# A change to a kernel

A Trainium2 kernel in raw Bass. Each change is traced through the code before it is run; then its result is given, and at the end why.

## The inputs

From the reference program:

~~~python
D_MODEL = 1024
BATCH = 1
SEQ = 256
DEPTH = 2
DEC_BATCH = 8
DEC_SEQ = 1
PAST_LEN = 2048
PAGE_SIZE = 128
D_POOL = D_MODEL // 2
N_POOL_GROUPS = 4
POOL_GROUP = D_POOL // N_POOL_GROUPS
POOL_WINDOWS = (2, 4, 8, 16)
POOL_BUF = max(POOL_WINDOWS) - 1
D_CONV = D_MODEL // 2
CONV_WIDTH = 31
CONV_BUF = CONV_WIDTH - 1
D_LRU = D_MODEL // 2
N_LRU_BLOCKS = 8
LRU_BLOCK = D_LRU // N_LRU_BLOCKS
LRU_CONV_WIDTH = 4
LRU_CONV_BUF = LRU_CONV_WIDTH - 1
LRU_C = 8.0
N_BRANCH = 3
IN_COLS = D_POOL + 2 * D_CONV + 2 * D_LRU + N_BRANCH * D_MODEL
D_FF = 2816
N_EXPERTS = 8
TOP_K = 2
D_EXPERT = 3584
N_DENSE = (DEPTH + 1) // 2
N_MOE = DEPTH // 2
ALPHA = (2.0 * DEPTH) ** 0.25
BETA = (8.0 * DEPTH) ** -0.25
LN_EPS = 1e-5
kernel_name = "hybrid_pool_conformer_rglru_decoder_step"
~~~

The reference program's inputs, by name, type and shape:

~~~text
x_prompt: float32 [1, 256, 1024]
x_sample: float32 [8, 1, 1024]
state_pool: float32 [2, 8, 15, 512]
state_conv: float32 [2, 8, 30, 512]
state_lru_conv: float32 [2, 8, 3, 512]
state_lru_h: float32 [2, 8, 512]
w_in: float32 [2, 1024, 5632]
b_gate: float32 [2, 3072]
w_pool: float32 [2, 4, 128, 128]
pool_scale: float32 [2, 512]
conv_w: float32 [2, 31, 512]
conv_b: float32 [2, 512]
conv_ln_g: float32 [2, 512]
conv_ln_b: float32 [2, 512]
lru_conv_w: float32 [2, 4, 512]
lru_conv_b: float32 [2, 512]
lru_wa: float32 [2, 8, 64, 64]
lru_ba: float32 [2, 512]
lru_wx: float32 [2, 8, 64, 64]
lru_bx: float32 [2, 512]
lru_lambda: float32 [2, 512]
w_br_pool: float32 [2, 512, 1024]
w_br_conv: float32 [2, 512, 1024]
w_br_lru: float32 [2, 512, 1024]
w_out: float32 [2, 1024, 1024]
ln1_g: float32 [2, 1024]
ln1_b: float32 [2, 1024]
ln2_g: float32 [2, 1024]
ln2_b: float32 [2, 1024]
ffn_w_gate: float32 [1, 1024, 2816]
ffn_w_up: float32 [1, 1024, 2816]
ffn_w_down: float32 [1, 2816, 1024]
moe_router: float32 [1, 1024, 8]
moe_w_gate: float32 [1, 8, 1024, 3584]
moe_w_up: float32 [1, 8, 1024, 3584]
moe_w_down: float32 [1, 8, 3584, 1024]
~~~

## The kernel

This version passes the check below. Parts that the changes do not touch are left out, as marked.

~~~python
from contextlib import ExitStack
import concourse.bass as bass
from concourse import mybir
P = 128
D = 1024
KT = D // P
TP, NS_ = 256, 8
T = TP + NS_
L = 2
C4 = 4
DB = C4 * P
CW, LW, PW = 31, 4, 16
WINDOWS = (2, 4, 8, 16)
D_FF, D_EX, NE = 2816, 3584, 8
ALPHA = (2.0 * L) ** 0.25
EPS = 1e-5
WS = 64.0
# ... lines 18 to 21 left out
TWICE = 5
# ... lines 23 to 26 left out
AHEAD = 5
AS_LANDED = (11,)
LOW_AT = [(5, 6), (7,), (9, 10), (11, 12), (13,), (), (15,), (17,), (19, 20), (21, 22), (), (24, 25),
          (26, 27, 28), (29,), (31, 32, 33, 34), ()]
# ... lines 31 to 36 stand in the diff
ALU = mybir.AluOpType
# ... lines 38 to 43 left out
C_ID, C_IO, C_TR, C_IC, C_IX, C_ALL = 0, P, P + CAP, 2 * P + CAP, 2 * P + CAP + 64, 2 * P + CAP + 72
IN_ORDER = [("glu", 2), ("val", 1), ("lru", 3), ("pool", 0), ("gelu", 4),
# ... lines 46 to 48 left out
MIX = 2 * len(IN_ORDER)
NF = D_FF // P
FG = [4] * (NF // 4) + ([NF % 4] if NF % 4 else [])
FFN = 4 * len(FG) + 2 * len(FG)
PRE = 2 * MIX + FFN
# ... lines 54 to 60 left out
BLOCKS = [[c for c in (b, b + 1) if c < NC] for b in range(0, NC, 2)]
# ... lines 62 to 78 left out
def split(n):
    return n - sum(as_landed(i) for i in range(min(n, PRE)))
def psum_plan():
    used = [0] * 8
    place = {}
    turn = [0]
    def put(name, bank=None):
        if bank is None:
            bank = turn[0] % 8
            turn[0] += 1
        place[name] = (bank, used[bank])
        used[bank] += 1
    for k in range(KT):
        put(("xT", k))
    for l in range(L):
        for s, what in enumerate(IN_ORDER):
# ... lines 95 to 122 left out
            if s == 6:
                for j in range(C4):
                    put(("pm", l, j))
            if s == 11:
                put(("cmean", l))
# ... lines 128 to 133 stand in the diff
                    put(("fg", g, j))
                for j in range(nf):
                    put(("fu", g, j))
            for h in range(2):
                put(("st_conv", 1, h))
            put(("st_pool", 1))
            put(("st_lru", 1))
            for j in range(KT):
# ... lines 142 to 154 stand in the diff
        put(("gath_lo", h), 1 + 2 * h)
# ... lines 156 to 160 left out
def first_visit(at):
    return isinstance(at[0], int) and at[0] == 0 and at[1] == 0
def trunk_kernel(nc, A, O):
    place, base = psum_plan()
    order = visit_order()
    with ExitStack() as ctx:
# ... lines 167 to 175 left out
        xh, xl = xhl[:, 0], xhl[:, 1]
# ... lines 177 to 184 left out
        def held(spec, **dims):
            n = 1
            for d in dims.values():
                n *= d
            held_at[0] += n
            return mixer_only[:, held_at[0] - n:held_at[0]].rearrange(spec, **dims)
# ... lines 191 to 198 left out
        sp4 = held("p (j l) -> p j l", j=C4, l=L)
        spt = held("p (i j l) -> p i j l", i=6, j=C4, l=L)
        sp8n = spt[:, 0]
# ... lines 202 to 207 stand in the diff
        iota = consts[:, C_IO:C_IO + CAP]
        tri = consts[:, C_TR:C_TR + P]
# ... lines 210 to 213 left out
        w_rt = sb("w_rt", [P, KT, NE])
        visits_i = sb("visits_i", [P, 1], I32)
        route = sb("route", [P, 10, 3, NE])
        route1 = sb("route1", [P, 8, 3])
        rank = sb("rank", [P, 3, NE])
# ... lines 219 to 221 left out
        order_i = sb("order_i", [P, NE], I32)
# ... lines 223 to 229 stand in the diff
        arena = sb("arena", [P, ARENA])
        at = [0]
        def carve(shape, dt=F32, start=None):
            n = 1
            for s in shape:
                n *= s
            words = n if dt == F32 else (n + 1) // 2
            o = at[0] if start is None else start
            at[0] = o + words
            assert at[0] <= ARENA
            v = arena[:, o:o + words]
            v = v.bitcast(dt)[:, 0:n] if dt != F32 else v
            if len(shape) == 2:
                v = v.rearrange("p (a b) -> p a b", a=shape[0])
            if len(shape) == 3:
                v = v.rearrange("p (a b c) -> p a b c", a=shape[0], b=shape[1])
            return v
# ... lines 247 to 253 left out
        at[0] = upool_at + C4 * (PW - 1 + TP)
# ... lines 255 to 292 left out
        zg_hi, zg_lo, mu_row, cd = [], [], [], []
# ... lines 294 to 299 left out
        xth = carve([3, D], F16, start=0)
        xtl = carve([3, D], F16)
        xgh = carve([KT, CAP], F16)
        xgl = carve([KT, CAP], F16)
        silu_at = at[0]
# ... lines 305 to 312 left out
        gsel = carve([3, 2], F16)
        tri16 = carve([P], F16)
        ones16 = carve([P], F16)
# ... lines 316 to 319 left out
        HOMES = [stage[:, (PRE + i) % SLOTS, :] for i in range(SLOTS)] + [
            mixer_only[:, 0:PIECE], mixer_only[:, PIECE:2 * PIECE], landing[:, 0, :], landing[:, 1, :],
            xhl.rearrange("p i k t -> p (i k t)").bitcast(F32)[:, 0:PIECE], scratch[:, 0:PIECE],
# ... lines 323 to 328 stand in the diff
        names = """ld_pard ld_first ld_x ld_const ld_par ld_state ld_small out_dma kept_dma y_out hi_done lo_done part_used
            x_hi x_split zeroed rows_zeroed dve gates_zeroed xc_ready xw_ready cw_ready prod_ready prod_used tanh_ready root_ready h_ready
            hg_ready br_hi bp_hi br_ready wsum_ready pooled_ready conv_done csq_done cv_ready silu_ready merge_done
# ... lines 332 to 338 stand in the diff
        bank_free = [sem(f"bank_free{i}") for i in range(8)]
        def bank(name):
            return ps[:, place[name][0], :]
        def filled(eng, name):
            b, k = place[name]
            eng.wait_ge(bank_full[b], k + 1)
        def empty(eng, name):
            b, k = place[name]
            if k:
                eng.wait_ge(bank_free[b], k)
        def read_out(eng, name):
            b, k = place[name]
            eng.wait_ge(bank_free[b], k + 1)
# ... lines 352 to 363 left out
        def free_of(name):
            return bank_free[place[name][0]]
        def full_of(name):
            return bank_full[place[name][0]]
# ... lines 368 to 378 left out
        def vec_d(name, l, d):
            r = 3 * L + VEC_D.index(name) * L + l
            return par_d[:, d, r:r + 1]
        def vec_all(name, l):
            r = 3 * L + VEC_D.index(name) * L + l
            return par_d[:, :, r:r + 1]
# ... lines 385 to 415 left out
        def wh(slot, k, c0, c1, width=512):
            return w_hi[:, slot, k * width + c0:k * width + c1]
        def wl(slot, k, c0, c1, width=512):
# ... lines 419 to 422 left out
            def did(self, ins):
                self.n += 1
                ins.then_inc(self.sem, 1)
                return self.n
            def after(self, n):
                self.eng.wait_ge(self.sem, n)
            def then(self, ins):
                self.after(self.did(ins))
# ... lines 431 to 497 left out
        BN, MU, VAR, STD, RSTD, SHIFT = slice(0, 12), slice(12, 13), slice(13, 14), slice(14, 15), slice(15, 16), slice(16, 17)
# ... lines 499 to 504 left out
        def _(sp):
# ... lines 506 to 535 left out
            def new_home(m):
# ... lines 537 to 540 left out
                elif m == 9:
                    sp.wait_ge(S["out_dma"], 16 * 8 * L)
                elif m == 10:
                    filled(sp, ("mix", L - 1, 15, 3))
                elif m == 11:
                    filled(sp, ("msq", 2))
# ... lines 547 to 556 stand in the diff
            sp.wait_ge(S["visits_ready"], 1)
            nr = sp.value_load(visits_i[0:1, 0:1], min_val=1, max_val=ROUNDS)
            with sp.If(nr > 1):
# ... lines 560 to 575 left out
        def _(pool):
# ... lines 577 to 579 left out
            def states(l):
# ... lines 581 to 586 left out
                pool.dma_start(lru_rows[l][0:NS_ * (LW - 1), :],
                               A["state_lru_conv"][l].rearrange("b r n -> (b r) n")).then_inc(S["ld_state"], 16)
                pool.dma_start(lru_rows[l][24:24 + NS_, :], A["state_lru_h"][l]).then_inc(S["ld_state"], 16)
            pool.wait_ge(stage_full[1], 16)
            states(0)
            for v in range(NE):
# ... lines 593 to 598 stand in the diff
            def small(l):
                pool.dma_start(w_pool[:, :, :], A["w_pool"][l].rearrange("g c d -> c g d")).then_inc(S["ld_small"], 16)
                for w, t in ((A["lru_wa"], w_a), (A["lru_wx"], w_x)):
                    for h in range(2):
                        pool.dma_start(t[64 * h:64 * h + 64, :, 64 * h:64 * h + 64],
# ... lines 604 to 610 stand in the diff
                    src, w = upool[:, j, :], 1
                    while w < WINDOWS[j]:
                        dst = wsum[:, 0 if (WINDOWS[j] // w).bit_length() % 2 else j, :]
                        lo_ = 2 * w - 1
                        i = G.tensor_tensor(dst[:, lo_:E_], src[:, lo_:E_], src[:, lo_ - w:E_ - w], ALU.add)
                        src, w = dst, 2 * w
# ... lines 617 to 621 left out
            def norm(q, tiles, l, g):
                for j in range(1, NSUM):
                    pool.wait_ge(S["zsq_ready"], q * KT + j + 1)
                    if j > 1:
                        pool.wait_ge(S["zadd"], q * (NSUM - 1) + j - 1)
                    G.tensor_tensor(zsqsum, zsq[:, 0, :] if j == 1 else zsqsum, zsq[:, j, :],
                                    ALU.add).then_inc(S["zadd"], 1)
                if q < 2:
                    pool.wait_ge(S["x_split"], (q + 1) * KT)
                    for j in range(KT):
                        nc.gpsimd.tensor_scalar(x[:, j, :], z[:, j, :], 1.0, vec_d(g, l, j), ALU.mult,
                                                ALU.add).then_inc(S["x_pool"], 1)
            for l in range(L):
# ... lines 635 to 653 left out
                read_out(pool, ("so", l))
                for dst, r0, r1 in ((O["conv_p"][l, 0], 0, 30), (O["pool_p"][l, 0], 30, 45), (O["lconv_p"][l, 0], 45, 48),
                                    (O["h_p"][l], 48, 49), (O["conv_s"][l, :, CW - 2, :], 49, 57),
# ... lines 657 to 670 stand in the diff
                    pool.dma_start(w_rt[:, :, :], A["moe_router"][0].rearrange("(k p) n -> p k n", p=P)
                                   ).then_inc(S["ld_small"], 16)
                    norm(1, [("fd", j) for j in range(KT)], l, "ln2_b")
# ... lines 674 to 692 left out
        def _(pe):
# ... lines 694 to 748 left out
            def keep_busy(out, n):
                for _ in range(n):
                    mm(out, ident16[:, :], spare_rows, start=True, stop=True, skip_group_check=True)
            def stats(q, tiles):
                mean, msq = ("mean", q), ("msq", q)
                empty(pe, mean)
                empty(pe, msq)
                last = KT - 1
                pe.wait_ge(S["zsum_ready"], (q + 1) * (NSUM - 1))
                mm(bank(mean)[:, 0:T], ones_d[:, :], zsum, start=True, stop=False, skip_group_check=True)
                read_out(pe, tiles[last])
                mm(bank(mean)[:, 0:T], ones_d[:, :], z[:, last, :], start=False, stop=True, skip_group_check=True
                   ).then_inc(full_of(mean), 1)
                pe.wait_ge(S["zadd"], (q + 1) * (NSUM - 1))
                mm(bank(msq)[:, 0:T], ones_d[:, :], zsqsum, start=True, stop=False, skip_group_check=True)
                pe.wait_ge(S["zsq_ready"], (q + 1) * KT)
                mm(bank(msq)[:, 0:T], ones_d[:, :], zsq[:, last, :], start=False, stop=True, skip_group_check=True
                   ).then_inc(full_of(msq), 1)
# ... lines 767 to 799 left out
            for l in range(L):
                b0 = mixer_piece(l)
                for s, what in enumerate(IN_ORDER):
# ... lines 803 to 869 left out
                    if s == 11:
                        pe.wait_ge(S["cw_ready"], l + 1)
                        for nm, src in (("cmean", conv), ("csq", conv_sq)):
# ... lines 873 to 880 left out
                            t.then_inc(full_of((nm, l)), 1)
                    if s == 13:
                        pe.wait_ge(S["packed"], 8 * (l + 1))
                        empty(pe, ("so", l))
                        for j in range(C4):
# ... lines 886 to 894 stand in the diff
                        for nm in ("fg", "fu"):
                            for half in range(2):
                                pe.wait_ge(S["lo_done"], split(n + 1))
# ... lines 898 to 908 left out
                    for half in range(2):
                        for g, nf in enumerate(FG):
                            pe.wait_ge(S["lo_done"], split(n + 1))
                            pe.wait_ge(S["f_split"], 4 * g + nf)
                            for j in range(4):
# ... lines 914 to 921 left out
                                if g == len(FG) - 1:
                                    t.then_inc(full_of(name), 1)
                            if g < len(FG) - 1:
                                t.then_inc(S["part_used"], 1)
# ... lines 926 to 958 stand in the diff
            pe.wait_ge(S["mask_ready"], 1)
            rk = bank("ranks")
# ... lines 961 to 1131 left out
        def _(act):
            fn = nc.scalar.activation
            def hi(n):
                if as_landed(n):
                    return
                tiles, width = pre_piece(n)[1:]
                act.wait_ge(*landed(n))
                if n >= SLOTS:
                    piece_done(act, n - SLOTS)
                if is_gate_up(n):
                    fn(paired(w_hi, n), as_loaded(n), ACT.Copy, scale=WS).then_inc(S["hi_done"], 1)
                else:
                    fn(w_hi[:, n % SLOTS, 0:tiles * width], home(n)[:, 0:tiles * width], ACT.Copy,
                       scale=WS).then_inc(S["hi_done"], 1)
            def norm(q, mean, l, g, b, piece):
                filled(act, mean)
                fn(stat[:, 0, :], bank(mean)[:, 0:T], ACT.Square).then_inc(S["m2_ready"], 1)
                if q in FOLDED:
                    fn(mu_row[q], bank(mean)[:, 0:T], ACT.Copy).then_inc(free_of(mean), 1)
                act.wait_ge(S["var_ready"], q + 1)
                fn(stat[:, 2, :], stat[:, 1, :], ACT.Sqrt).then_inc(S["std_ready"], 1)
# ... lines 1153 to 1166 stand in the diff
                for i, name in enumerate((g, b)):
                    t = fn(zg_hi[q][:, :, T + i:T + i + 1], vec_all(name, 0), ACT.Copy)
                t.then_inc(S["zg_part"], 1)
# ... lines 1170 to 1244 left out
            for l in range(L):
                b0 = mixer_piece(l)
                for s, what in enumerate(IN_ORDER):
# ... lines 1248 to 1347 left out
                    if s == 11:
# ... lines 1349 to 1352 left out
                        for j in range(C4):
                            act.wait_ge(S["cv_ready"], l * C4 + j + 1)
                            fn(conv_sq[:, j, :], conv[:, j, :], ACT.Silu, bias=vec("conv_ln_b", l, j),
                               scale=vec("conv_ln_g", l, j)).then_inc(S["silu_ready"], 1)
# ... lines 1357 to 1362 stand in the diff
                            fn(xh[:, d, :], merged[:, d, :], ACT.Copy).then_inc(S["mg_hi"], 1)
                        n = ("so", l)
                        filled(act, n)
# ... lines 1366 to 1371 stand in the diff
                            read_out(act, ("mix", l, s, j))
# ... lines 1373 to 1380 stand in the diff
                        if g == 0 and 0 in FOLDED:
# ... lines 1382 to 1386 left out
                        for j in range(0 if g == 0 and 0 in FOLDED else nf):
# ... lines 1388 to 1390 left out
                            fn(silu_d[:, j, :], bank(("fg", g, j))[:, 0:T], ACT.Silu,
                               scale=1 / WS).then_inc(free_of(("fg", g, j)), 1)
# ... lines 1393 to 1400 left out
                    for half in range(2):
# ... lines 1402 to 1407 left out
                        for j in range(4 * half, 4 * half + 4):
                            read_out(act, ("fd", j))
                            if j == 0:
                                gain_columns(1, "ln2_g", "ln2_b")
# ... lines 1412 to 1428 stand in the diff
                    fn(xgh[:, 4 * h:4 * h + 4, 0:cap], ps[:, 6 + h, 0:4 * cap].rearrange("p (k c) -> p k c", k=4),
                       ACT.Copy).then_inc(bank_free[6 + h], 1)
# ... lines 1431 to 1436 stand in the diff
                       scale=gate_slot[0:cap, 0:1]).then_inc(S[("y_hi", "y_hi_b")[h]], 1)
# ... lines 1438 to 1519 left out
        def _(dve):
            V = nc.vector
            own = Steps(dve, S["dve"])
            def lo(n):
                if as_landed(n):
                    return
                tiles, width = pre_piece(n)[1:]
                sl = n % SLOTS
                dve.wait_ge(S["hi_done"], split(n + 1))
                if is_gate_up(n):
                    V.scalar_tensor_tensor(paired(w_lo, n), as_loaded(n), WS, paired(w_hi, n),
                                           ALU.mult, ALU.subtract).then_inc(S["lo_done"], 1)
                else:
                    V.scalar_tensor_tensor(w_lo[:, sl, 0:tiles * width], home(n)[:, 0:tiles * width], WS,
                                           w_hi[:, sl, 0:tiles * width], ALU.mult, ALU.subtract).then_inc(S["lo_done"], 1)
            def norm(q, mean, msq, scale, l, g, bias):
# ... lines 1536 to 1558 left out
                dve.wait_ge(S["std_ready"], q + 1)
                own.then(V.reciprocal(stat[:, 0, :], stat[:, 2, :]))
                for j in range(KT):
                    if j == KT - 1 and q not in FOLDED:
# ... lines 1563 to 1580 stand in the diff
            def add_sum(q, j):
# ... lines 1582 to 1586 left out
            def x_lo(q, l, bias, j):
                dve.wait_ge(S["x_hi"], (q + 1) * KT + j + 1)
                V.scalar_tensor_tensor(xl[:, j, :], z[:, j, :], vec_d(bias, l, j), xh[:, j, :], ALU.add,
                                       ALU.subtract).then_inc(S["x_split"], 1)
# ... lines 1591 to 1610 left out
                    V.tensor_tensor(out[:, j, :], out[:, j, :], stat[:, 0, :], ALU.mult).then_inc(S["fix_ready"], 1)
# ... lines 1612 to 1648 left out
            for l in range(L):
# ... lines 1650 to 1712 left out
                for s, what in enumerate(IN_ORDER):
# ... lines 1714 to 1829 left out
                    if s == 11:
# ... lines 1831 to 1849 left out
                        for j in range(C4):
                            dve.wait_ge(S["br_hi"], (2 * l + 1) * C4 + j + 1)
                            V.tensor_tensor(brl[:, j, :], conv_sq[:, j, :], brh[:, j, :],
# ... lines 1853 to 1858 stand in the diff
                            d = what[1] * 4 + j
# ... lines 1860 to 1862 left out
                            V.scalar_tensor_tensor(z[:, d, :], x[:, d, :], WS * ALPHA, bank(name)[:, 0:T], ALU.mult,
                                                   ALU.add).then_inc(free_of(name), 1)
                            add_up(2 * l, d, name)
                            if l == 0 and d:
# ... lines 1867 to 1876 stand in the diff
                        normed_sums(0, [("fg", 0, j) for j in range(4)], silu_d)
                    n = MIX
# ... lines 1879 to 1899 left out
                    for half in range(2):
# ... lines 1901 to 1904 left out
                        for j in range(4 * half, 4 * half + 4):
# ... lines 1906 to 1908 left out
                            V.scalar_tensor_tensor(z[:, j, :], x[:, j, :], WS * ALPHA, bank(name)[:, 0:T], ALU.mult,
                                                   ALU.add).then_inc(free_of(name), 1)
                            add_up(1, j, name)
                            if j:
                                gained_lo(1, j - 1, "ln2_g", "ln2_b")
# ... lines 1914 to 1930 stand in the diff
                own.then(V.tensor_tensor(route[:, 8], src, m.unsqueeze(2).to_broadcast(big), ALU.is_equal))
                own.then(V.tensor_tensor(route[:, 8], route[:, 8], idx_w.unsqueeze(1).to_broadcast(big), ALU.mult))
# ... lines 1933 to 1935 left out
            largest(lg, route[:, 2], route1[:, 0, :])
# ... lines 1937 to 1943 stand in the diff
                    wait(dve, "gath_lo", h, b)
                    V.tensor_copy(xgl[:, 4 * h:4 * h + 4, 0:cap], ps[:, b, 0:4 * cap].rearrange("p (k c) -> p k c", k=4)
                                  ).then_inc(bank_free[b], 1)
            def token_lo(i, h):
# ... lines 1948 to 1955 stand in the diff
            rk = bank("ranks")
            own.did(V.tensor_tensor(route[:, 9, 0:2, :], rk[:, 0:2 * NE].rearrange("p (i e) -> p i e", i=2),
# ... lines 1958 to 1965 left out
            dve.wait_ge(S["rows_zeroed"], 2)
# ... lines 1967 to 1972 stand in the diff
            V.tensor_scalar(rank_v[:, :, 0:1], rank[:, :, 0:1], float(CAPS[0]), None, ALU.subtract
                            ).then_inc(S["rank_next"], 1)
            V.tensor_scalar(count[:, 0, :], rk[:, 3 * NE:4 * NE], float(D), None, ALU.mult
                            ).then_inc(free_of("ranks"), 1)
# ... lines 1977 to 2037 left out
            def y_lo(at):
                cap = CAPS[(at[1] - 1) % NE]
                for h in range(2):
                    dve.wait_ge(S[("y_hi", "y_hi_b")[h]], so_far(at, 1, 0))
# ... lines 2042 to 2049 stand in the diff
                V.tensor_tensor(z[:, ds, :], z[:, ds, :], ps[:, 4:8, 0:T], ALU.add).then_inc(bank_free[4], 1)
            def lo_v(at, m):
                n = PRE + at[1] * VISIT + m
                dve.wait_ge(S["hi_done"], so_far((at[0], 0), VISIT, split(n + 1)))
# ... lines 2054 to 2059 left out
            def visit(at):
                cap = CAPS[at[1] % NE]
                for q in range(VISIT):
# ... lines 2063 to 2087 left out
                    if kind == "u" and part == n_pieces(blk) - 1:
# ... lines 2089 to 2091 left out
                        V.tensor_tensor(hl[:, hs, 0:4 * cap], h_e[:, 0:len(cs), 0:4 * cap], hh[:, hs, 0:4 * cap],
# ... lines 2093 to 2098 stand in the diff
                select((at[0], at[1] + 1))
# ... lines 2100 to 2178 left out
def kernel(**inputs):
# ... lines 2180 to 2184 left out
    for name in _INS:
        arrays[f"in_{name}"] = np.ascontiguousarray(inputs[name])
        ins[name] = nc.dram_tensor(f"in_{name}", arrays[f"in_{name}"].shape, F32, kind="ExternalInput").ap()
    arrays["in_consts"] = constants()
    ins["consts"] = nc.dram_tensor("in_consts", (P, C_ALL), F32, kind="ExternalInput").ap()
# ... lines 2190 to 2194 left out
~~~

## The check

Each version is built for the chip and then run in the instruction-level simulator with its race detector on. The run must end, and the outputs must be finite and agree with the reference within bounds. A version can fail by a data race, a semaphore race, a deadlock, NaN or inf, wrong values, a read of memory that it has not written, or a refusal by the build. The simulator fills memory that was never written with NaN and refuses most reads of bytes that still belong to an earlier tile. The race detector takes semaphore waits and drains, with what follows from them, as order. Queue order serves between TensorE's matmuls and transposes, except in the row-tile case below; on another engine it does not order a compute instruction's write after an earlier compute instruction's read, whatever the distance. It also counts as data races, when nothing orders them, two engines on one PSUM bank and 32-partition quadrant, reads included; two matmuls from different row tiles of one tiling mode into one bank and quadrant; and two Pool instructions in which different Q7 cores both read or both write the same 16 partitions, the cores being counted from each operand's start partition. A wait on an engine's compute instruction covers its earlier compute instructions. Most reads of SBUF or PSUM bytes last written under another tensor's name are refused, padding included.

## Change 1, to the kernel above

~~~diff
--- before.py
+++ after.py
@@ -31,6 +31,7 @@
 LOW_LATER = {1: 8, 5: 14, 6: 16, 7: 18, 10: 23, 13: 30}
 LOW_LAST = (35, 36)
 FOLDED = (0, 1)
+ROWS = 97
 F32 = mybir.dt.float32
 F16 = mybir.dt.float16
 I32 = mybir.dt.int32
@@ -128,6 +129,9 @@
                 put(("csq", l))
             if s == 13:
                 put(("so", l))
+                if l:
+                    put(("cd",))
+                    turn[0] += 3
         if l == 0:
             for g, nf in enumerate(FG):
                 for j in range(nf):
@@ -142,13 +146,12 @@
                 put(("fd", j))
             put(("mean", 1))
             put(("msq", 1))
-    put("logits_t", 2)
-    for i, bank in enumerate((6, 7, 3)):
+    for i, bank in enumerate((6, 7, 0)):
         put(("xtok", i, 0), bank)
-    for i, bank in enumerate((4, 5, 0)):
+    put("logits", 1)
+    for i, bank in enumerate((2, 3, 4)):
         put(("xtok", i, 1), bank)
-    put("logits", 1)
-    put("ranks", 2)
+    put("ranks", 5)
     for h in range(2):
         put(("gath_hi", h), 6 + h)
     for h in range(2):
@@ -202,6 +205,7 @@
         ones_d = held("p (a d) -> p a d", a=1, d=P)[:, 0]
         ones_b = held("p (a d) -> p a d", a=1, d=P)[:, 0]
         stat = held("p (i t) -> p i t", i=3, t=T)
+        row_mask = held("p (a d) -> p a d", a=1, d=2)[:, 0]
         assert held_at[0] <= 3 * PIECE
         consts = sb("consts", [P, C_ALL])
         ident = consts[:, C_ID:C_ID + P]
@@ -223,7 +227,6 @@
         gate_split = sb("gate_split", [P, 3, NE, 2], F16)
         gate_slot = sb("gate_slot", [P, 1])
         ident16 = sb("ident16", [P, P], F16)
-        logit_rows = stat[0:NE, 1, :]
         spare_rows = consts[:, 0:2 * P].bitcast(F16)
         NORM_IDLE = 19
         ARENA = 13008
@@ -323,6 +326,16 @@
             x.rearrange("p k t -> p (k t)")[:, 0:PIECE], mixer_only[:, 2 * PIECE:]]
         assert len(HOMES) == RING
         y_rows = carve([3, D], start=silu_at)
+        s_rows = carve([T], F16, start=silu_at)
+        cd_rows = carve([NE + 1], F16)
+        rs_tok = carve([3])
+        assert at[0] <= silu_at + D
+        gb_land = carve([D], start=silu_at + D)
+        gb_rows = carve([D], F16)
+        gb_cols = carve([KT, ROWS])
+        mu_all, std_all = carve([T]), carve([T])
+        gain_z, bias_z = carve([KT]), carve([KT])
+        assert at[0] <= silu_at + 4 * D
         GAIN_HOME = 2
         gain_bias = HOMES[GAIN_HOME].rearrange("p (i d) -> p i d", i=2)
         ps = ctx.enter_context(nc.psum_tensor("ps", [P, 8, 512], F32))
@@ -332,7 +345,7 @@
             mg_ready mg_hi mg_split packed zsq_ready m2_ready var_ready std_ready nz_ready norm_ready
             f_hi f_split gd_ready gs_ready mask_ready visits_ready sp_abs sp_exp sp_done x_pool zadd zsum_ready ld_x2 pool
             xt_hi order_ready caps_set tri_ready gsel_ready onehot_ready rank_next e_hi e_split y_hi y_hi_b cm2_ready cvar_ready cstd_ready
-            zg_part zg_split mu_saved cd_ready fix_ready act_ready z_start ld_gain var_tok std_tok shift_tok plain_tok gained_s rows_done_p rows_done_s""".split()
+            zg_part zg_split mu_saved cd_ready fix_ready act_ready masked gb_ld gb_hi gb_lo gb_ready cols_ready cd_hi cd_lo cd_rows_ready s_zero s_hi s_split zg_rows rs_ready gain_ready z_norm mu_kept z_start ld_gain var_tok std_tok shift_tok plain_tok gained_s rows_done_p rows_done_s""".split()
         S = {n: sem(n) for n in names}
         stage_full = [sem(f"stage_full{i}") for i in range(RING)]
         bank_full = [sem(f"bank_full{i}") for i in range(8)]
@@ -547,10 +560,11 @@
                 elif 12 <= m < 11 + TWICE:
                     sp.wait_ge(S["lo_done"], split(PRE + m - 12 + 1))
                 elif m == 11 + TWICE:
+                    sp.wait_ge(S["std_ready"], 3)
+                    sp.wait_ge(S["gain_ready"], 2)
+                elif m == 12 + TWICE:
                     filled(sp, "logits")
-                elif m == 12 + TWICE:
                     filled(sp, ("xtok", 2, 1))
-                    sp.wait_ge(S["z_start"], KT)
                 elif m == 13 + TWICE:
                     sp.wait_ge(S["lo_done"], split(PRE + TWICE))
             visits(0, True)
@@ -593,6 +607,14 @@
                 for i in range(2):
                     nc.gpsimd.memset(cap_v[:, i, v:v + 1], (i + 1.0) * CAPS[v]).then_inc(S["caps_set"], 1)
                 nc.gpsimd.memset(cap_v[:, 2, v:v + 1], PLACES[v] - 1.0).then_inc(S["caps_set"], 1)
+            G = nc.gpsimd
+            G.memset(row_mask[:], 0.0).then_inc(S["masked"], 1)
+            pool.wait_ge(S["masked"], 1)
+            for a, b in ((0, 2), (32, 33), (64, 66), (96, 97)):
+                G.memset(row_mask[a:b, 0:1], 1.0).then_inc(S["masked"], 1)
+            for a in (64, 96):
+                G.memset(row_mask[a:a + 1, 1:2], 1.0).then_inc(S["masked"], 1)
+            pool.wait_ge(S["masked"], 7)
             nc.gpsimd.memset(w_a[:], 0.0).then_inc(S["gates_zeroed"], 1)
             nc.gpsimd.memset(w_x[:], 0.0).then_inc(S["gates_zeroed"], 1)
             pool.wait_ge(S["gates_zeroed"], 2)
@@ -604,7 +626,6 @@
                                        w[l].rearrange("(j h) c d -> h c j d", h=2)[h]).then_inc(S["ld_small"], 16)
             small(0)
             own = Steps(pool, S["pool"])
-            G = nc.gpsimd
             def pool_windows():
                 E_ = PW - 1 + TP
                 for j in reversed(range(C4)):
@@ -657,14 +678,29 @@
                                     (O["pool_s"][l, :, PW - 2, :], 57, 65), (O["lconv_s"][l, :, LW - 2, :], 65, 73),
                                     (O["h_s"][l], 73, 81)):
                     pool.dma_start(dst, so_out[r0:r1, :]).then_inc(S["out_dma"], 16)
+                if l == 1:
+                    for a, b, name in ((0, 64, "ln1_g"), (64, ROWS, "ln1_b")):
+                        pool.dma_start(gb_land[a:b, :], A[name][1, :].partition_broadcast(b - a)).then_inc(S["gb_ld"], 16)
+                    G.memset(s_rows[0:ROWS, :], 0.0).then_inc(S["s_zero"], 1)
+                    for t, name in ((gain_z, "ln1_g"), (bias_z, "ln1_b")):
+                        G.tensor_scalar(t.unsqueeze(2), vec_all(name, 1), WS * ALPHA, 0.0, ALU.mult, ALU.add
+                                        ).then_inc(S["gain_ready"], 1)
+                    pool.wait_ge(S["mg_split"], 2 * KT)
+                    for what in (xtl[:, 2, :], xth[:, 2, :]):
+                        G.memset(what, 0.0).then_inc(S["rows_zeroed"], 1)
+                    pool.wait_ge(S["gb_hi"], 1)
+                    pool.wait_ge(S["gain_ready"], 2)
+                    pool.wait_ge(S["rows_zeroed"], 2)
+                    G.tensor_tensor(gb_rows[0:2, :], gb_land[0:2, :], gb_rows[0:2, :], ALU.subtract).then_inc(S["gb_lo"], 1)
+                    pool.wait_ge(S["gb_lo"], 1)
+                    G.tensor_tensor(gb_rows[64:66, :], gb_land[64:66, :], gb_rows[64:66, :], ALU.subtract
+                                    ).then_inc(S["gb_lo"], 1)
+                    pool.wait_ge(S["gb_lo"], 2)
                 norm(2 * l, [("mix", l, 14 + j // 4, j % 4) for j in range(KT)], l, "ln1_b")
                 if l == 1:
-                    pool.wait_ge(S["nz_ready"], 3 * KT)
-                    for what in (xtl[:, 2, :], xth[:, 2, :]):
-                        G.memset(what, 0.0).then_inc(S["rows_zeroed"], 1)
                     for j in range(KT):
-                        pool.wait_ge(S["norm_ready"], j + 1)
-                        G.tensor_scalar(z[:, j, :], x[:, j, :], WS * ALPHA, 0.0, ALU.mult, ALU.add
+                        pool.wait_ge(S["z_norm"], j + 1)
+                        G.tensor_scalar(z[:, j, :], z[:, j, :], 1.0, bias_z[:, j:j + 1], ALU.mult, ALU.add
                                         ).then_inc(S["z_start"], 1)
                 if l == 0:
                     states(1)
@@ -886,9 +922,17 @@
                             t = nc.tensor.transpose(bank(("so", l))[0:81, j * P:(j + 1) * P], so[:, j, 0:81],
                                                     ident)
                         t.then_inc(full_of(("so", l)), 1)
+                        if l:
+                            pe.wait_ge(S["cols_ready"], 1)
+                            pe.wait_ge(S["ld_small"], 16 * 11)
+                            empty(pe, ("cd",))
+                            for k in range(KT):
+                                t = mm(bank(("cd",))[0:ROWS, 0:NE], gb_cols[:, k, :], w_rt[:, k, :], start=(k == 0),
+                                       stop=(k == KT - 1))
+                            t.then_inc(full_of(("cd",)), 1)
                 OUT = [("mix", l, 14 + j // 4, j % 4) for j in range(KT)]
-                if l or 0 not in FOLDED:
-                    stats(2 * l, OUT)
+                if l == 0 and 0 not in FOLDED:
+                    stats(0, OUT)
                 if l == 0:
                     n = MIX
                     for g, nf in enumerate(FG):
@@ -926,33 +970,46 @@
                             n += 1
                     if 1 not in FOLDED:
                         stats(1, FD)
-            pe.wait_ge(S["ld_small"], 16 * 11)
-            empty(pe, "logits_t")
-            keep_busy(bank("logits_t"), NORM_IDLE - 3)
-            for k in range(KT):
-                pe.wait_ge(S["norm_ready"], k + 1)
-                t = mm(bank("logits_t")[0:NE, 0:T], w_rt[:, k, :], x[:, k, :], start=(k == 0), stop=(k == KT - 1))
-            t.then_inc(full_of("logits_t"), 1)
             def token_rows(k):
                 for i in range(3):
                     n = P if i < 2 else NS_
                     name = ("xtok", i, k // 4)
                     if k % 4 == 0:
                         empty(pe, name)
-                    t = nc.tensor.transpose(bank(name)[0:n, k % 4 * P:(k % 4 + 1) * P], x[:, k, i * P:i * P + n], ident)
-                    if k % 4 == 3:
-                        t.then_inc(full_of(name), 1)
-            token_rows(0)
-            token_rows(1)
-            read_out(pe, "logits_t")
+                    mm(bank(name)[0:n, k % 4 * P:(k % 4 + 1) * P], x[:, k, i * P:i * P + n], ident, start=(k % 4 == 0),
+                       stop=False, skip_group_check=True)
+            for k in range(4):
+                pe.wait_ge(S["zg_rows"], k + 1)
+                token_rows(k)
+            stats(2, OUT)
+            pe.wait_ge(S["zg_rows"], KT)
             empty(pe, "logits")
+            lgt = bank("logits")
             for i in range(3):
                 n = P if i < 2 else NS_
-                t = nc.tensor.transpose(bank("logits")[0:n, i * NE:(i + 1) * NE], logit_rows[:, i * P:i * P + n],
-                                        ident[0:NE, 0:NE])
+                for k in range(KT):
+                    mm(lgt[0:n, i * NE:(i + 1) * NE], x[:, k, i * P:i * P + n], w_rt[:, k, :], start=(i + k == 0), stop=False,
+                       skip_group_check=True)
+            for k in range(4, KT):
+                token_rows(k)
+            pe.wait_ge(S["s_split"], 2)
+            pe.wait_ge(S["cd_rows_ready"], 1)
+            read_out(pe, ("cd",))
+            for i in range(3):
+                n = P if i < 2 else NS_
+                s_tok = s_rows[0:ROWS, i * P:i * P + n]
+                mm(lgt[0:n, 3 * NE + i:3 * NE + i + 1], s_tok, cd_rows[0:ROWS, NE:NE + 1], start=False, stop=True,
+                   skip_group_check=True)
+                t = mm(lgt[0:n, i * NE:(i + 1) * NE], s_tok, cd_rows[0:ROWS, 0:NE], start=False, stop=True,
+                       skip_group_check=True)
             t.then_inc(full_of("logits"), 1)
-            for k in range(2, KT):
-                token_rows(k)
+            pe.wait_ge(S["gb_ready"], 1)
+            for h in range(2):
+                for i in range(3):
+                    n = P if i < 2 else NS_
+                    name = ("xtok", i, h)
+                    mm(bank(name)[0:n, :], s_rows[0:ROWS, i * P:i * P + n], gb_rows[0:ROWS, h * 512:(h + 1) * 512],
+                       start=False, stop=True, skip_group_check=True).then_inc(full_of(name), 1)
             empty(pe, "ranks")
             keep_busy(bank("ranks"), 2)
             pe.wait_ge(S["tri_ready"], 2)
@@ -1153,14 +1210,41 @@
                 hi(piece)
                 for j in range(KT):
                     act.wait_ge(S["nz_ready"], q * KT + j + 1)
-                    if q < 2:
-                        fn(xh[:, j, :], z[:, j, :], ACT.Identity, bias=vec_d(b, l, j)).then_inc(S["x_hi"], 1)
-                    else:
-                        fn(x[:, j, :], z[:, j, :], ACT.Identity, bias=vec_d(b, l, j), scale=vec_d(g, l, j)
-                           ).then_inc(S["norm_ready"], 1)
-                if q == 2:
-                    fn(tri16, tri, ACT.Copy).then_inc(S["tri_ready"], 1)
-                    hi(PRE + AHEAD)
+                    fn(xh[:, j, :], z[:, j, :], ACT.Identity, bias=vec_d(b, l, j)).then_inc(S["x_hi"], 1)
+            def norm_by_token():
+                mean = ("mean", 2)
+                filled(act, mean)
+                fn(stat[:, 0, :], bank(mean)[:, 0:T], ACT.Square).then_inc(S["m2_ready"], 1)
+                act.wait_ge(S["s_zero"], 1)
+                fn(s_rows[0:33, :], bank(mean)[0:33, 0:T], ACT.Copy, scale=-1.0).then_inc(S["s_hi"], 1)
+                fn(mu_all, bank(mean)[:, 0:T], ACT.Copy).then_inc(free_of(mean), 1)
+                act.wait_ge(S["var_ready"], 3)
+                fn(std_all, stat[:, 1, :], ACT.Sqrt).then_inc(S["std_ready"], 1)
+                act.wait_ge(S["std_ready"], 3)
+                fn(s_rows[64:ROWS, :], std_all[64:ROWS, :], ACT.Copy).then_inc(S["s_hi"], 1)
+                act.wait_ge(S["gb_lo"], 2)
+                top_rows(gb_land, gb_rows, D, S["gb_ready"], (0, 64))
+                fn(tri16, tri, ACT.Copy).then_inc(S["tri_ready"], 1)
+                for h in range(2):
+                    for i in range(3):
+                        n = P if i < 2 else NS_
+                        if i == 2:
+                            act.wait_ge(S["rows_zeroed"], 2)
+                        if i + h == 0:
+                            act.wait_ge(S["rs_ready"], 1)
+                        name = ("xtok", i, h)
+                        filled(act, name)
+                        fn(xth[0:n, i, h * 512:(h + 1) * 512], bank(name)[0:n, :], ACT.Copy, scale=rs_tok[0:n, i:i + 1]
+                           ).then_inc(S["xt_hi"], 1)
+                act.wait_ge(S["gd_ready"], 1)
+                fn(route1[:, 4, :], route1[:, 3, :], ACT.Sigmoid)
+                fn(route1[:, 5, :], route1[:, 3, :], ACT.Sigmoid, scale=-1.0).then_inc(S["gs_ready"], 1)
+                for n in (PRE + AHEAD - 1, PRE + AHEAD):
+                    hi(n)
+            def top_rows(src, dst, width, done, rows=(0, 32, 64)):
+                for a in rows:
+                    t = fn(dst[a:a + 1, 0:width], src[a:a + 1, 0:width], ACT.Copy)
+                t.then_inc(done, 1)
             def gain_columns(q, g, b):
                 if q not in FOLDED:
                     return
@@ -1357,6 +1441,10 @@
                         for j in range(C4):
                             act.wait_ge(S["silu_ready"], l * C4 + j + 1)
                             fn(brh[:, j, :], conv_sq[:, j, :], ACT.Copy).then_inc(S["br_hi"], 1)
+                    if s == 12 and l:
+                        for a, b, name in ((0, 64, "ln1_g"), (64, ROWS, "ln1_b")):
+                            t = fn(gb_cols[:, :, a:b], vec_all(name, 1).to_broadcast([P, KT, b - a]), ACT.Copy)
+                        t.then_inc(S["cols_ready"], 1)
                     if s == 13:
                         for d in range(KT):
                             act.wait_ge(S["mg_ready"], l * KT + d + 1)
@@ -1366,6 +1454,15 @@
                         if l:
                             act.wait_ge(S["out_dma"], 16 * 8 * l)
                         fn(so_out[0:81, :], bank(n)[0:81, :], ACT.Copy).then_inc(free_of(n), 1)
+                        if l:
+                            filled(act, ("cd",))
+                            act.wait_ge(S["masked"], 7)
+                            fn(cd_rows[0:ROWS, 0:NE], bank(("cd",))[0:ROWS, 0:NE], ACT.Copy, scale=row_mask[0:ROWS, 0:1]
+                               ).then_inc(S["cd_hi"], 1)
+                            fn(cd_rows[0:ROWS, NE:NE + 1], row_mask[0:ROWS, 1:2], ACT.Copy).then_inc(S["cd_rows_ready"], 1)
+                            act.wait_ge(S["gb_ld"], 32)
+                            fn(gb_rows[0:ROWS, :], gb_land[0:ROWS, :], ACT.Copy, scale=row_mask[0:ROWS, 0:1]
+                               ).then_inc(S["gb_hi"], 1)
                     if kind == "out":
                         for j in range(4):
                             d = what[1] * 4 + j
@@ -1373,8 +1470,15 @@
                             fn(zsq[:, d, :], z[:, d, :], ACT.Square).then_inc(S["zsq_ready"], 1)
                             if l == 0:
                                 gained_hi(0, d, "ln1_g")
-                norm(2 * l, ("mean", 2 * l), l, "ln1_g", "ln1_b", b0 + MIX - 1 + AHEAD)
+                            else:
+                                fn(x[:, d, :], z[:, d, :], ACT.Copy, scale=vec_d("ln1_g", 1, d)).then_inc(S["zg_rows"], 1)
+                        if l and s == 14:
+                            act.wait_ge(S["cd_lo"], 1)
+                            top_rows(bank(("cd",)), cd_rows, NE, free_of(("cd",)))
+                if l:
+                    norm_by_token()
                 if l == 0:
+                    norm(0, ("mean", 0), 0, "ln1_g", "ln1_b", b0 + MIX - 1 + AHEAD)
                     n = MIX
                     f = 0
                     for g, nf in enumerate(FG):
@@ -1412,17 +1516,6 @@
                             fn(zsq[:, j, :], z[:, j, :], ACT.Square).then_inc(S["zsq_ready"], 1)
                             gained_hi(1, j, "ln2_g")
                     norm(1, ("mean", 1), 0, "ln2_g", "ln2_b", n - 1 + AHEAD)
-            for h in range(2):
-                for i in range(3):
-                    n = P if i < 2 else NS_
-                    if i == 2:
-                        act.wait_ge(S["rows_zeroed"], 2)
-                    name = ("xtok", i, h)
-                    filled(act, name)
-                    fn(xth[0:n, i, h * 512:(h + 1) * 512], bank(name)[0:n, :], ACT.Copy).then_inc(S["xt_hi"], 1)
-            act.wait_ge(S["gd_ready"], 1)
-            fn(route1[:, 4, :], route1[:, 3, :], ACT.Sigmoid)
-            fn(route1[:, 5, :], route1[:, 3, :], ACT.Sigmoid, scale=-1.0).then_inc(S["gs_ready"], 1)
             def gather_hi(cap, wait):
                 for h in range(2):
                     wait(act, "gath_hi", h, 6 + h)
@@ -1431,6 +1524,7 @@
             def y_hi(at):
                 cap = CAPS[(at[1] - 1) % NE]
                 act.wait_ge(*in_visit(bank_free, 7, at, -2))
+                act.wait_ge(S["z_start"], KT)
                 for h in range(2):
                     act.wait_ge(*in_visit(bank_full, 4 + h, at, -1))
                     fn(yh[0:cap, h * 512:(h + 1) * 512], ps[0:cap, 4 + h, :], ACT.Copy,
@@ -1563,18 +1657,47 @@
                         dve.wait_ge(*read[0])
                     elif j:
                         own.after(own.n)
-                    if q < 2:
-                        t = V.scalar_tensor_tensor(z[:, j, :], z[:, j, :], vec_d(g, l, j), stat[:, 0, :], ALU.mult,
-                                                   ALU.mult)
-                    else:
-                        t = V.tensor_tensor(z[:, j, :], z[:, j, :], stat[:, 0, :], ALU.mult)
-                    t.then_inc(S["nz_ready"], 1)
+                    V.scalar_tensor_tensor(z[:, j, :], z[:, j, :], vec_d(g, l, j), stat[:, 0, :], ALU.mult,
+                                           ALU.mult).then_inc(S["nz_ready"], 1)
                     if j < KT - 1:
                         centre(j + 1)
-                    if q < 2 and j:
+                    if j:
                         x_lo(q, l, bias, j - 1)
-                if q < 2:
-                    x_lo(q, l, bias, KT - 1)
+                x_lo(q, l, bias, KT - 1)
+            def norm_by_token():
+                mean, msq = ("mean", 2), ("msq", 2)
+                filled(dve, msq)
+                dve.wait_ge(S["m2_ready"], 3)
+                V.tensor_tensor(stat[:, 1, :], bank(msq)[:, 0:T], stat[:, 0, :], ALU.subtract).then_inc(free_of(msq), 1)
+                read_out(dve, msq)
+                V.tensor_scalar(stat[:, 1, :], stat[:, 1, :], 0.0, EPS * WS * WS, ALU.max, ALU.add).then_inc(S["var_ready"], 1)
+                dve.wait_ge(S["s_hi"], 1)
+                read_out(dve, mean)
+                V.scalar_tensor_tensor(s_rows[32:33, :], mu_all[32:33, :], -1.0, s_rows[32:33, :], ALU.mult, ALU.subtract
+                                       ).then_inc(S["s_split"], 1)
+                V.memset(gsel[:, :, :], 0.0).then_inc(S["e_split"], 1)
+                own.did(V.memset(route[:, 1], 0.0))
+                own.did(V.memset(rank[:, :, :], -1.0))
+                own.did(V.memset(rs_tok[:, :], 1.0))
+                V.memset(ones16, 1.0 / D).then_inc(S["tri_ready"], 1)
+                dve.wait_ge(S["s_hi"], 2)
+                V.tensor_tensor(s_rows[96:97, :], std_all[96:97, :], s_rows[96:97, :], ALU.subtract).then_inc(S["s_split"], 1)
+                own.after(own.n)
+                filled(dve, "logits")
+                lgt = bank("logits")
+                own.did(V.reciprocal(rs_tok[:, 0:2], lgt[:, 3 * NE:3 * NE + 2]))
+                V.reciprocal(rs_tok[0:NS_, 2:3], lgt[0:NS_, 3 * NE + 2:3 * NE + 3]).then_inc(S["rs_ready"], 1)
+                own.did(V.tensor_copy(lg[:, 0:2, :], lgt[:, 0:2 * NE].rearrange("p (i e) -> p i e", i=2)))
+                V.tensor_copy(lg[0:NS_, 2, :], lgt[0:NS_, 2 * NE:3 * NE]).then_inc(free_of("logits"), 1)
+                read_out(dve, "logits")
+                own.after(own.n)
+            def z_normed(j):
+                if j == 0:
+                    dve.wait_ge(S["gain_ready"], 2)
+                    own.then(V.reciprocal(std_all, std_all))
+                own.then(V.tensor_tensor(z[:, j, :], z[:, j, :], mu_all, ALU.subtract))
+                V.scalar_tensor_tensor(z[:, j, :], z[:, j, :], gain_z[:, j:j + 1], std_all, ALU.mult, ALU.mult
+                                       ).then_inc(S["z_norm"], 1)
             def add_up(q, j, name):
                 read_out(dve, name)
                 add_sum(q, j)
@@ -1853,6 +1976,10 @@
                                             ALU.subtract).then_inc(S["br_ready"], 1)
                     if s == 13:
                         merge(s, "mg_ready", merged_lo, b0 + LOW_LATER[s])
+                    if l and s == 14:
+                        dve.wait_ge(S["cd_hi"], 1)
+                        V.scalar_tensor_tensor(cd_rows[0:66, 0:NE], bank(("cd",))[0:66, 0:NE], row_mask[0:66, 0:1],
+                                               cd_rows[0:66, 0:NE], ALU.mult, ALU.subtract).then_inc(S["cd_lo"], 1)
                     if kind == "out":
                         for j in range(4):
                             name = ("mix", l, s, j)
@@ -1867,10 +1994,10 @@
                                 gained_lo(0, d - 1, "ln1_g", "ln1_b")
                 if l == 0:
                     gained_lo(0, KT - 1, "ln1_g", "ln1_b")
-                if l or 0 in FOLDED:
-                    lo(b0 + LOW_LAST[0])
-                norm(2 * l, ("mean", 2 * l), ("msq", 2 * l), WS, l, "ln1_g", "ln1_b")
                 if l == 0:
+                    if 0 in FOLDED:
+                        lo(b0 + LOW_LAST[0])
+                    norm(0, ("mean", 0), ("msq", 0), WS, 0, "ln1_g", "ln1_b")
                     for m in LOW_LAST[0 in FOLDED:]:
                         lo(m)
                     if 0 in FOLDED:
@@ -1914,17 +2041,8 @@
                     gained_lo(1, KT - 1, "ln2_g", "ln2_b")
                     norm(1, ("mean", 1), ("msq", 1), WS, 0, "ln2_g", "ln2_b")
                     lo(n - 1 + AHEAD)
-            V.memset(gsel[:, :, :], 0.0).then_inc(S["e_split"], 1)
             lg = route[:, 1]
-            own.then(V.memset(lg, 0.0))
-            own.did(V.memset(rank[:, :, :], -1.0))
-            V.memset(ones16, 1.0 / D).then_inc(S["tri_ready"], 1)
-            filled(dve, "logits_t")
-            V.tensor_copy(logit_rows, bank("logits_t")[0:NE, 0:T]).then_inc(free_of("logits_t"), 1)
-            filled(dve, "logits")
-            own.did(V.tensor_copy(lg[:, 0:2, :], bank("logits")[:, 0:2 * NE].rearrange("p (i e) -> p i e", i=2)))
-            V.tensor_copy(lg[0:NS_, 2, :], bank("logits")[0:NS_, 2 * NE:3 * NE]).then_inc(free_of("logits"), 1)
-            read_out(dve, "logits")
+            norm_by_token()
             big = [P, 3, NE]
             def largest(src, sel, m):
                 own.then(V.tensor_reduce(m, src, X, ALU.max))
@@ -1937,7 +2055,8 @@
             own.then(V.scalar_tensor_tensor(route[:, 3], route[:, 2], -1e30, lg, ALU.mult, ALU.add))
             largest(route[:, 3], route[:, 4], route1[:, 1, :])
             V.tensor_tensor(mask16, route[:, 2], route[:, 4], ALU.add).then_inc(S["mask_ready"], 1)
-            V.tensor_tensor(route1[:, 3, :], route1[:, 0, :], route1[:, 1, :], ALU.subtract).then_inc(S["gd_ready"], 1)
+            own.then(V.tensor_tensor(route1[:, 3, :], route1[:, 0, :], route1[:, 1, :], ALU.subtract))
+            V.tensor_tensor(route1[:, 3, :], route1[:, 3, :], rs_tok, ALU.mult).then_inc(S["gd_ready"], 1)
             def gather_lo(cap, wait):
                 for h in range(2):
                     b = 1 + 2 * h
@@ -1948,8 +2067,8 @@
                 name = ("xtok", i, h)
                 dve.wait_ge(S["xt_hi"], 3 * h + i + 1)
                 n = P if i < 2 else NS_
-                V.tensor_tensor(xtl[0:n, i, h * 512:(h + 1) * 512], bank(name)[0:n, :],
-                                xth[0:n, i, h * 512:(h + 1) * 512], ALU.subtract).then_inc(free_of(name), 1)
+                V.scalar_tensor_tensor(xtl[0:n, i, h * 512:(h + 1) * 512], bank(name)[0:n, :], rs_tok[0:n, i:i + 1],
+                                       xth[0:n, i, h * 512:(h + 1) * 512], ALU.mult, ALU.subtract).then_inc(free_of(name), 1)
             token_lo(0, 0)
             dve.wait_ge(S["mask_ready"], 1)
             filled(dve, "ranks")
@@ -1967,6 +2086,7 @@
             token_lo(2, 0)
             for i in range(3):
                 token_lo(i, 1)
+            lo(PRE + AHEAD - 2)
             gather_lo(CAPS[0], lambda e, part, h, b: filled(e, (part, h)))
             for m in range(AHEAD - 1, AHEAD + 1):
                 lo(PRE + m)
@@ -2042,8 +2162,8 @@
                     V.scalar_tensor_tensor(yl[0:cap, h * 512:(h + 1) * 512], ps[0:cap, 4 + h, :], gate_slot[0:cap, 0:1],
                                            yh[0:cap, h * 512:(h + 1) * 512], ALU.mult, ALU.subtract
                                            ).then_inc(bank_free[4 + h], 1)
-            dve.wait_ge(S["z_start"], KT)
             def scatter_add(at, batch):
+                dve.wait_ge(S["z_start"], KT)
                 for b in range(4, 8):
                     dve.wait_ge(*in_visit(bank_full, b, at, batch))
                 ds = slice(4 * batch, 4 * batch + 4)
@@ -2093,6 +2213,8 @@
                                         ALU.subtract).then_inc(S["e_split"], len(cs))
                     if first_visit(at) and 0 < q < 7:
                         sort_experts(q - 1)
+                    if first_visit(at) and 10 <= q < 10 + KT:
+                        z_normed(q - 10)
                     if at[1] < NE - 1 or q + SLOTS < VISIT:
                         lo_v(at, q + SLOTS)
             def next_round(at):
~~~

### Trace

1. Hunks in order.
- `ROWS = 97`.
- Plan: `("cd",)` plus three skipped turns after `so` of layer 1; `logits_t` dropped; `xtok` on 6, 7, 0 and 2, 3, 4; `logits` on 1; `ranks` on 5.
- `row_mask` is held in `mixer_only`; `logit_rows` dropped.
- Arena views from `silu_at`: `s_rows`, `cd_rows`, `rs_tok`, `gb_land`, `gb_rows`, `gb_cols`, `mu_all`, `std_all`, `gain_z`, `bias_z`.
- Seventeen semaphore names.
- SP home waits.
- Pool: mask, gain/bias rows, final `z` step.
- PE: `cd`, `token_rows` as matmuls, `logits` from x.
- ACT: `norm_by_token`, `top_rows`, `x` as gain times `z`.
- DVE: `norm_by_token`, `z_normed`, `cd_lo`, scaled `token_lo`, moved `lo`.

2. Arena. `s_rows` takes 132 words, `cd_rows` 5, `rs_tok` 3: 140, under D. From `silu_at + 1024`: 1024 + 512 + 776 + 528 + 16 = 2856, ending at 3880, under 4096. `mu_all` starts at 3336, beyond the 3072 words of `y_rows`. All are views of one tensor, so no name clash arises. The mixer's other carves are left out, so aliasing with live layer-1 buffers cannot be settled here.

3. Could `xtok` in banks 6, 7, 0 deadlock with `mean`, which PE fills after `token_rows(0..3)`? With `cd` on bank c, `turn` places the out tiles on c+4..c+11 if each out piece puts four, with `mean` and `msq` then on c+4 and c+5. The lines that place them are left out. Choosing 6, 7, 0 fits c = 0, giving mean 4 and msq 5; then `xtok(2,1)` on 4 and `ranks` on 5 come after them. No cycle shows.

4. `cd` bank. PE fills it after `so`; ACT reads it (`cd_hi`), DVE waits `cd_hi` and reads it, ACT waits `cd_lo`, then `top_rows` releases it. No two engines overlap. The next tile there, in piece 15 under c = 0, waits for this release, which ACT makes at the end of its s == 14. DVE's part precedes its own out work in s == 14. No wait points forward.

5. Row algebra. Mask column 0 is one in rows 0, 1, 32, 64, 65, 96. `cd_rows` first holds masked high parts; DVE replaces rows 0:66 with low parts; `top_rows` restores 0, 32, 64; 96 stays high. `s_rows` 0..32 hold the high part of -mu, with 32 becoming the low part (`-mu - hi`); 64..96 hold high std, with 96 low. The products are hi·hi, hi·lo, lo·hi for both. Rows 33..63 come from the Pool memset, which ACT awaits through `s_zero`. Column `NE` has ones in 64 and 96, so it yields std. `gb_rows` follows the same pattern, with only 0 and 64 restored because Pool touched only 0:2 and 64:66. The values are right.

6. PSUM bits. `token_rows` sets start at k = 0 only; the bank's bits are cleared on that start, so k = 1..3 land on clear columns and overwrite, as the Trainium skill's PSUM page says. The 512-wide matmul then adds. For `logits`, `start=(i + k == 0)` with M = 128 clears all quadrants; groups i = 1, 2 and columns 24..26 find clear bits. Sound.

7. Does each reader wait for its writers? `gb_rows` rows 1 and 65 are Pool's; ACT waits `gb_lo` 2 before `gb_ready`, which PE awaits. `cd_rows`: `cd_rows_ready`, then `read_out(("cd",))`. `s_rows`: `s_split` 2, each increment after the matching `s_hi`. `w_rt`: `ld_small` 176, and its DMA comes in layer 0's `norm(1)` part. `gb_ld` reaches 32 from two DMAs. `masked`: 1 + 4 + 2 = 7.

8. `x[:, d, :]` is overwritten by ACT while DVE's product reads it? The context `read_out(act, ("mix", l, s, j))` precedes, so DVE's read is complete. SP reloads that home after `filled` of `logits` and `xtok(2,1)`, and every PE read of x is earlier in PE order; the skill states matmuls complete in program order.

9. `std_all` is inverted in place. Its earlier readers are ACT's `s_rows` copy, covered by `s_hi` 2, and DVE's own subtraction. Queue order alone would not do, but DVE waits for `logits`, which PE fills only after `s_split` 2. Closed. `z` readers (PE stats, ACT square and gain copy, Pool sums) all precede `logits` through PE's waits. Each `z_normed` step waits on its own subtraction before the product; Pool waits `z_norm` j + 1.

10. Scale. z becomes (z - mu)·g·WS·ALPHA/std, then + b·WS·ALPHA: the old value. Top-2 on logits multiplied by positive std keeps the order; the gate difference is multiplied by `rs_tok`, with unused lanes of column 2 set to 1.0. `own.after` orders the memset before the reciprocal. `xth` and `xtl` both use `rs_tok`; ACT waits `rs_ready`.

11. Piece accounting. The removed `lo(b0 + 35)` for layer 1 is PRE + 3, equal to the new `lo(PRE + AHEAD - 2)`. The removed `hi` pieces PRE + 4 and PRE + 5 reappear in `norm_by_token`. SP's m = 15 waits that later `lo`; it feeds only later homes. m = 16 waits `std_ready` 3, which follows both stats matmuls and, on ACT, the `row_mask` reads; DVE's mask read is covered by `cd_lo`. `gain_ready` 2 covers Pool's vector reads.

12. ACT order: `gb_lo`, `rs_ready`, `rows_zeroed` all come from work independent of ACT's later steps. `y_hi` and `scatter_add` wait `z_start` 8, fed at q = 10..17 of the first visit, ahead of the next visit. This assumes VISIT is at least 18; its line is left out. No cycle.

13. Legality. The new two-SBUF-input instructions start in matching quadrants (0, 32, 64, 96). DVE takes one PSUM tensor each. Pool touches only SBUF. Small row writes start at 0, 32, 64, 96. Seventeen semaphores are modest beside the 256 on the core, of which some are reserved, though the prior total is not printed.

14. Weighing. The riskiest access is the early write into arena bytes: `gb_cols` at s == 12, `s_rows` after `so`, and the row zeroing moved from `nz_ready` to `mg_split`. The zeroing closes through `mg_split` 2·KT; the others rest on a left-out layout. Nothing printed fails, and `std_all` inversion closes through `filled(dve, "logits")`. The forecast is a pass, with a race in the arena as the residual risk.

Verdict before the run: it passes the check (chance of passing: 73 in 100).

### Result

The version passed the check.

## Why change 1 passed

A near version failed with a data race:

~~~text
RaceCondition: Serialization hazard (Pool instruction with Q7 core 4 reading SBUF partitions 64-79 then Pool instruction with Q7 core 0 reading SBUF partitions 64-79): the earlier instruction is Pool instruction #155 and engine Pool is only synchronized with Pool instructions through #142 when the current instruction issues; two Q7 cores both reading, or both writing, the same 16 SBUF partitions at the same time can corrupt data and hang the Pool engine (seen on trn2 hardware). Make the Pool engine wait for the earlier instruction's completion before it issues the current one.
Earlier instruction:
[cut]
~~~

From that version to this one:

~~~diff
--- before.py
+++ after.py
@@ -690,7 +690,11 @@
                         G.memset(what, 0.0).then_inc(S["rows_zeroed"], 1)
                     pool.wait_ge(S["gb_hi"], 1)
-                    for a in (0, 64):
-                        G.tensor_tensor(gb_rows[a:a + 2, :], gb_land[a:a + 2, :], gb_rows[a:a + 2, :], ALU.subtract
-                                        ).then_inc(S["gb_lo"], 1)
+                    pool.wait_ge(S["gain_ready"], 2)
+                    pool.wait_ge(S["rows_zeroed"], 2)
+                    G.tensor_tensor(gb_rows[0:2, :], gb_land[0:2, :], gb_rows[0:2, :], ALU.subtract).then_inc(S["gb_lo"], 1)
+                    pool.wait_ge(S["gb_lo"], 1)
+                    G.tensor_tensor(gb_rows[64:66, :], gb_land[64:66, :], gb_rows[64:66, :], ALU.subtract
+                                    ).then_inc(S["gb_lo"], 1)
+                    pool.wait_ge(S["gb_lo"], 2)
                 norm(2 * l, [("mix", l, 14 + j // 4, j % 4) for j in range(KT)], l, "ln1_b")
                 if l == 1:
~~~

The place most easily broken is Pool's pair of subtractions on `gb_rows`. In a Pool compute instruction the Q7 cores are counted from the operand's start partition (settled rule). `gb_rows[0:2, :]` puts partitions 0 and 1 on core 0; `gb_rows[64:66, :]` also starts at core 0, now on partitions 64 and 65. A full-height Pool instruction before or after serves partitions 64-79 with core 4. Those include the `gain_z`/`bias_z` `tensor_scalar` steps and the `xtl`/`xth` memsets before the pair, and the Pool sums in `norm` after it.

The near version issued both subtractions after only `pool.wait_ge(S["gb_hi"], 1)`. Its message has core 4 reading partitions 64-79, then core 0 reading the same, with Pool synchronized only through #142 while the earlier instruction is #155. The earlier one is likely a full-height `gain_ready` instruction: those read SBUF, and the memsets do not.

Here `pool.wait_ge(S["gain_ready"], 2)` closes that read pair and `pool.wait_ge(S["rows_zeroed"], 2)` the write pair. `pool.wait_ge(S["gb_lo"], 2)` keeps the following full-height instructions behind core 0's work at 64. The mask memsets starting at 32, 64 and 96 are likewise fenced, by `S["masked"]` 1 before and 7 after.

On a chip. No chip run of this version is shown, and a pass in the simulator leaves that open.

The trace in hindsight. The forecast was right, but the trace never tested the risk that the near version met. Step 7 covers `gb_lo` 2 only as ACT's wait, and step 13 passes Pool with "Pool touches only SBUF", without counting Q7 cores from start partitions 0 and 64.

Step 14 is right that the other early writes "rest on a left-out layout": `s_rows` and `gb_cols` are printed as carves from `silu_at`, but which mixer buffers share those words is left out. Step 6 is inexact in "sets start at k = 0 only": `start=(k % 4 == 0)` also starts at k = 4, for the other three banks, and its conclusion holds for both. Step 9 wrongly lists "Pool sums" among the readers of `z`: the printed Pool sums in `norm` add `zsq`.

The recounted arena sums hold: 140, 2856, 3880, with `mu_all` at 3336. Steps 2, 3 and 12 leaned on left-out lines: the mixer's carves, the placement of the out tiles, and VISIT. The pass settles these as far as the simulator's checks go: no race, deadlock or wrong value arose from them.

To carry over. When Pool instructions start at a partition other than 0, count the Q7 cores from each operand's start and look for a Pool wait between them and neighbouring Pool instructions that read or write the same 16 partitions through another core.
